# A change to a kernel

A Trainium2 kernel in Tile. Each change is traced through the code before it is run; then its result is given, and at the end why.

## The reference

~~~python
import jax, jax.numpy as jnp
from jax import lax
import numpy as np
D_MODEL = 1024
BATCH = 1
SEQ = 512
DEPTH = 2
N_MIXERS = 2
D_FF = 2816
FFN_RES = 0.5
CONV_WIDTH = 31
CONV_PAD = (CONV_WIDTH - 1) // 2
GLU_WIDTH = 2 * D_MODEL
HGRN_HEAD_DIM = 128
HGRN_HEADS = D_MODEL // HGRN_HEAD_DIM
HGRN_N_PROJ = 5
CHUNK = 64
EPS = 1e-6
N_CONV_LAYERS = (DEPTH + 1) // 2
N_HGRN_LAYERS = DEPTH // 2
kernel_name = "conformer_hgrn2_interleaved_encoder"
def rms_norm(x, g):
    xf = x.astype(jnp.float32)
    y = xf * lax.rsqrt(jnp.mean(jnp.square(xf), axis=-1, keepdims=True) + EPS)
    return (y * g).astype(x.dtype)
def layer_norm(x, g, b):
    xf = x.astype(jnp.float32)
    mu = jnp.mean(xf, axis=-1, keepdims=True)
    var = jnp.mean(jnp.square(xf - mu), axis=-1, keepdims=True)
    return ((xf - mu) * lax.rsqrt(var + EPS) * g + b).astype(x.dtype)
def swiglu(h, w13, w2):
    gate, up = jnp.split(h @ w13, 2, axis=-1)
    return (jax.nn.silu(gate) * up) @ w2
def conformer_conv(h, w_pw1, b_pw1, w_dw, b_dw, ln_g, ln_b, w_pw2, b_pw2):
    a, gate = jnp.split(h @ w_pw1 + b_pw1, 2, axis=-1)
    u = a * jax.nn.sigmoid(gate)
    u = lax.conv_general_dilated(
        u, w_dw[:, None, :].astype(u.dtype), window_strides=(1,),
        padding=[(CONV_PAD, CONV_PAD)],
        dimension_numbers=("NWC", "WIO", "NWC"),
        feature_group_count=D_MODEL) + b_dw
    u = layer_norm(u, ln_g, ln_b)
    return jax.nn.silu(u) @ w_pw2 + b_pw2
def chunk_gated_linear_recurrence(q, k, v, logf):
    B, S, H, DK = q.shape
    DV = v.shape[-1]
    nc = S // CHUNK
    def to_chunks(t):
        return t.reshape(B, nc, CHUNK, H, t.shape[-1]).transpose(1, 0, 3, 2, 4)
    causal_in_chunk = jnp.tril(jnp.ones((CHUNK, CHUNK), dtype=bool))[:, :, None]
    def step(state, xs):
        qc, kc, vc, lf = xs
        b = jnp.cumsum(lf, axis=2)
        diff = b[:, :, :, None, :] - b[:, :, None, :, :]
        decay = jnp.exp(jnp.where(causal_in_chunk, diff, -jnp.inf))
        scores = jnp.einsum("bhtk,bhsk,bhtsk->bhts", qc, kc, decay)
        o = (jnp.einsum("bhts,bhsv->bhtv", scores, vc)
             + jnp.einsum("bhtk,bhkv->bhtv", qc * jnp.exp(b), state))
        b_last = b[:, :, -1:, :]
        state = (jnp.exp(b_last)[:, :, 0, :, None] * state
                 + jnp.einsum("bhsk,bhsv->bhkv", kc * jnp.exp(b_last - b), vc))
        return state, o
    s0 = jnp.zeros((B, H, DK, DV), jnp.float32)
    _, outs = lax.scan(step, s0, (to_chunks(q), to_chunks(k), to_chunks(v), to_chunks(logf)))
    return outs.transpose(1, 0, 3, 2, 4).reshape(B, S, H, DV)
def hgrn2_bidirectional(h, w_in, lb_fwd, lb_bwd, gn_g, w_out):
    B, S, _ = h.shape
    H, DK = HGRN_HEADS, HGRN_HEAD_DIM
    proj = h @ w_in
    q, i, zf_f, zf_b, g = jnp.split(proj, HGRN_N_PROJ, axis=-1)
    q = jax.nn.silu(q.astype(jnp.float32)).reshape(B, S, H, DK)
    v = i.astype(jnp.float32).reshape(B, S, H, DK)
    def gates(zf, lb):
        z = zf.astype(jnp.float32).reshape(B, S, H, DK)
        lbh = lb.reshape(H, DK)
        logf = jnp.log(lbh + (1.0 - lbh) * jax.nn.sigmoid(z))
        k = (1.0 - lbh) * jax.nn.sigmoid(-z)
        return logf, k
    logf_f, k_f = gates(zf_f, lb_fwd)
    logf_b, k_b = gates(zf_b, lb_bwd)
    o_fwd = chunk_gated_linear_recurrence(q, k_f, v, logf_f)
    o_bwd = jnp.flip(chunk_gated_linear_recurrence(
        jnp.flip(q, 1), jnp.flip(k_b, 1), jnp.flip(v, 1), jnp.flip(logf_b, 1)), 1)
    o = o_fwd + o_bwd
    o = o * lax.rsqrt(jnp.mean(jnp.square(o), axis=-1, keepdims=True) + EPS)
    o = o * gn_g.reshape(H, DK) * jax.nn.silu(g.astype(jnp.float32)).reshape(B, S, H, DK)
    return o.reshape(B, S, D_MODEL).astype(h.dtype) @ w_out
def setup_inputs(seed: int = 0) -> dict:
    key = jax.random.key(seed)
    ks = jax.random.split(key, 20)
    D, F = D_MODEL, D_FF
    nrm = jax.random.normal
    f32 = jnp.float32
    return {
        "x": nrm(ks[0], (BATCH, SEQ, D), f32),
        "norm_g": 1.0 + 0.02 * nrm(ks[1], (DEPTH, 3, D), f32),
        "ffn_w13": nrm(ks[2], (DEPTH, 2, D, 2 * F), f32) * D ** -0.5,
        "ffn_w2": nrm(ks[3], (DEPTH, 2, F, D), f32) * F ** -0.5,
        "conv_w_pw1": nrm(ks[4], (N_CONV_LAYERS, D, GLU_WIDTH), f32) * D ** -0.5,
        "conv_b_pw1": 0.02 * nrm(ks[5], (N_CONV_LAYERS, GLU_WIDTH), f32),
        "conv_w_dw": nrm(ks[6], (N_CONV_LAYERS, CONV_WIDTH, D), f32) * CONV_WIDTH ** -0.5,
        "conv_b_dw": 0.02 * nrm(ks[7], (N_CONV_LAYERS, D), f32),
        "conv_ln_g": 1.0 + 0.02 * nrm(ks[8], (N_CONV_LAYERS, D), f32),
        "conv_ln_b": 0.02 * nrm(ks[9], (N_CONV_LAYERS, D), f32),
        "conv_w_pw2": nrm(ks[10], (N_CONV_LAYERS, D, D), f32) * D ** -0.5,
        "conv_b_pw2": 0.02 * nrm(ks[11], (N_CONV_LAYERS, D), f32),
        "hgrn_w_in": nrm(ks[12], (N_HGRN_LAYERS, D, HGRN_N_PROJ * D), f32) * D ** -0.5,
        "hgrn_lb": 0.1 * nrm(ks[13], (2, DEPTH, D), f32),
        "hgrn_gn_g": 1.0 + 0.02 * nrm(ks[14], (N_HGRN_LAYERS, D), f32),
        "hgrn_w_out": nrm(ks[15], (N_HGRN_LAYERS, D, D), f32) * D ** -0.5,
        "final_g": 1.0 + 0.02 * nrm(ks[16], (D,), f32),
    }
def reference(x, norm_g, ffn_w13, ffn_w2, conv_w_pw1, conv_b_pw1, conv_w_dw, conv_b_dw,
              conv_ln_g, conv_ln_b, conv_w_pw2, conv_b_pw2, hgrn_w_in, hgrn_lb,
              hgrn_gn_g, hgrn_w_out, final_g):
    lb_table = jnp.cumsum(jax.nn.softmax(hgrn_lb.astype(jnp.float32), axis=1), axis=1)
    lb_table = lb_table - lb_table[:, :1]
    for layer in range(DEPTH):
        x = x + FFN_RES * swiglu(rms_norm(x, norm_g[layer, 0]), ffn_w13[layer, 0], ffn_w2[layer, 0])
        h = rms_norm(x, norm_g[layer, 1])
        j = layer // N_MIXERS
        if layer % N_MIXERS == 0:
            mix = conformer_conv(h, conv_w_pw1[j], conv_b_pw1[j], conv_w_dw[j], conv_b_dw[j],
                                 conv_ln_g[j], conv_ln_b[j], conv_w_pw2[j], conv_b_pw2[j])
        else:
            mix = hgrn2_bidirectional(h, hgrn_w_in[j], lb_table[0, layer], lb_table[1, layer],
                                      hgrn_gn_g[j], hgrn_w_out[j])
        x = x + mix
        x = x + FFN_RES * swiglu(rms_norm(x, norm_g[layer, 2]), ffn_w13[layer, 1], ffn_w2[layer, 1])
    return rms_norm(x, final_g)
_drawn_inputs = setup_inputs
def setup_inputs(seed=0):
    import zlib
    import numpy as np
    out = dict(_drawn_inputs(seed))
    spreads = {}
    factors = {'conv_b_pw1': 3.354,
     'conv_ln_g': 3.911,
     'conv_ln_b': 3.812,
     'hgrn_lb': 8.0,
     'hgrn_gn_g': 24.34,
     'final_g': 8.182,
     'conv_b_pw2': 4.564}
    for name, (base, spread) in spreads.items():
        noise = np.random.default_rng([zlib.crc32(name.encode()), seed]).standard_normal(out[name].shape)
        drawn = base * np.exp(spread * noise) if base else spread * noise
        out[name] = __import__('jax').numpy.asarray(drawn.astype(out[name].dtype))
    for name, factor in factors.items():
        out[name] = (out[name] * factor).astype(out[name].dtype)
    return out
~~~

## The kernel

This version passes the check below. Parts that the changes do not touch are left out, as marked.

~~~python
# ... lines 1 to 3 stand in the diff
import concourse.tile as tile
from concourse import mybir
from concourse.masks import make_identity
from concourse._compat import with_exitstack
F32 = mybir.dt.float32
F32R = mybir.dt.float32r
I32 = mybir.dt.int32
U8 = mybir.dt.uint8
AF = mybir.ActivationFunctionType
ALU = mybir.AluOpType
P = 128
D = 1024
S = 512
KD = D // P
NFF = 2816 // P
HALF = NFF // 2
W = 31
PAD = 15
EPS = 1e-6
NH = 8
NOUT = 6
C_NORM = 0
C_FINAL = 48
C_BPW1 = 56
C_BDW = 72
C_LNG = 80
C_LNB = 88
C_BPW2 = 96
C_LB = 104
# ... lines 33 to 40 stand in the diff
    cst = ctx.enter_context(tc.tile_pool(name="cst", bufs=1))
    xp = ctx.enter_context(tc.tile_pool(name="xp", bufs=1))
    wp = ctx.enter_context(tc.tile_pool(name="wp", bufs=3))
    tp = ctx.enter_context(tc.tile_pool(name="tp", bufs=2))
    ps = ctx.enter_context(tc.tile_pool(name="ps", bufs=6, space=bass.MemoryType.PSUM))
    def psum(tag="mm"):
        return ps.tile([P, S], F32, name=tag, tag=tag, bufs=6 if tag == "mm" else 2)
    plan = []
    def plan_ffn(f):
        for half in range(2):
            for j in range(HALF):
                plan.append((w13[f, half * HALF + j], [1024, 1024]))
            for o in range(KD):
                plan.append((w2[f, half, o], [6 * P, 5 * P]))
    def plan_kout(i):
        for kp in range(4):
            plan.append((kout[i, kp], [768, 768]))
        plan.append((kout2[i], [1024, 1024]))
    plan_ffn(0)
    for j in range(KD):
        plan.append((pw1[j], [1024, 1024]))
# ... lines 62 to 69 left out
    for w_ in win_order:
        n = int(w_[1:])
        if w_[0] == "i":
            plan.append((win_i[n], [1024, 1024]))
        else:
            plan.append((win[n, 0 if w_[0] == "a" else 1], [1024, 1024]))
    plan_kout(1)
    plan_ffn(3)
    raws = {}
    parts = []
    for ci, (src, sizes) in enumerate(plan):
        off = 0
        for sz in sizes:
            parts.append((ci, off, sz))
            off += sz
    state = {"dma": 0, "split": 0, "use": 0}
    ready = {}
    def wdma(upto):
        while state["dma"] < min(upto, len(plan)):
            ci = state["dma"]
# ... lines 90 to 103 stand in the diff
            ci, off, sz = parts[i]
            wdma(ci + 1)
# ... lines 106 to 116 stand in the diff
        i = state["use"]
        wsplit(i + 1)
        state["use"] += 1
        return ready.pop(i)
    def wnext():
        wsplit(state["use"] + 1)
        ci = parts[min(state["split"], len(parts) - 1)][0]
        wdma(ci + 2)
    def mm3(o, wh, wl, ah, al, first, last):
        nc.tensor.matmul(o, lhsT=wh, rhs=ah, start=first, stop=False)
        nc.tensor.matmul(o, lhsT=wh, rhs=al, start=False, stop=False)
        nc.tensor.matmul(o, lhsT=wl, rhs=ah, start=False, stop=last)
    xs = [xp.tile([P, S], F32, name=f"x{k}", tag=f"x{k}") for k in range(KD)]
# ... lines 130 to 139 stand in the diff
        nc.gpsimd.dma_start(mf[:, :(b - a) * P], masks[:, a * P:b * P])
        nc.gpsimd.tensor_copy(msk[:, a:b, :].rearrange("p l t -> p (l t)"), mf[:, :(b - a) * P])
    ident = cst.tile([P, P], F32, name="ident")
    make_identity(nc, ident)
    ones = cst.tile([P, P], F32, name="ones")
    nc.gpsimd.memset(ones, 1.0)
    def col(c):
        return vec[:, c:c + 1]
    def rsqrt4(r, m, n=4):
        g = tp.tile([P, 4], I32, name="rg", tag="rg")
# ... lines 150 to 183 stand in the diff
            nc.scalar.activation(sq, xs[k], AF.Square)
            nc.gpsimd.tensor_tensor(norm["ss"], norm["ss"], sq, op=ALU.add)
    def norm_stats_pe():
        a = psum("aux")
        token_sum(norm["ss"], a)
        m = tp.tile([P, 4], F32, name="ms", tag="ms")
        nc.vector.tensor_scalar(m, a[:, 0:4], 1.0 / D, EPS, op0=ALU.mult, op1=ALU.add)
# ... lines 191 to 199 stand in the diff
    def rs():
        return norm["rs"]
    class Lead:
        def __init__(self):
            self.n = 0
            self.held = []
        def group(self):
            self.n += 1
            if self.n == 2:
                norm_stats_pe()
            if self.n == 3:
                norm_bc()
                for f in self.held:
                    f()
                self.held = []
        def evac(self, f):
            if self.n < 3:
                self.held.append(f)
            else:
                f()
    def proj(lead, a_hi, a_lo, hook=None):
        hi, lo = wget()
        o = psum()
        for k in range(KD):
            sl = slice(k * P, (k + 1) * P)
            mm3(o, hi[:, sl], lo[:, sl], a_hi[k], a_lo[k], k == 0, k == KD - 1)
            if hook is not None:
                hook()
# ... lines 228 to 241 stand in the diff
                    gl.append(l_)
                    def evac(pg=pg, pu=pu, h_=h_, l_=l_):
                        gs = tp.tile([P, S], F32, name="t0", tag="t0")
                        nc.vector.tensor_tensor(gs, pg, rs(), op=ALU.mult)
                        us = tp.tile([P, S], F32, name="t1", tag="t1")
                        nc.vector.tensor_tensor(us, pu, rs(), op=ALU.mult)
                        sg = tp.tile([P, S], F32, name="t2", tag="t2")
                        nc.scalar.activation(sg, gs, AF.Silu)
                        nc.vector.tensor_tensor(us, us, sg, op=ALU.mult)
                        nc.scalar.copy(h_, us)
                        nc.vector.tensor_tensor(l_, us, h_.bitcast(F32), op=ALU.subtract)
                    lead.evac(evac)
                for o in range(KD):
                    p = psum()
                    for k in range(HALF):
                        if k in (0, 6):
                            hi, lo = wget()
                            base = k
                        sl = slice((k - base) * P, (k - base + 1) * P)
                        mm3(p, hi[:, sl], lo[:, sl], gh[k], gl[k], k == 0, k == HALF - 1)
                        if k == 5:
                            wnext()
                    wnext()
                    nc.vector.scalar_tensor_tensor(xs[o], p, 0.5, xs[o], op0=ALU.mult, op1=ALU.add)
                    if half == 1:
                        next_prep(o)
    def k_outer(a_hi, a_lo, evac, hook=None):
        acc = [psum() for _ in range(NOUT)]
        for kp in range(4):
            ws = []
            if kp < 3:
                for kk in range(2):
                    k = 2 * kp + kk
                    hi, lo = wget()
                    for o in range(NOUT):
                        sl = slice(o * P, (o + 1) * P)
                        mm3(acc[o], hi[:, sl], lo[:, sl], a_hi[k], a_lo[k], k == 0, False)
                        if hook is not None:
                            hook()
                    wnext()
            else:
                ws = [wget(), wget()]
                for o in range(NOUT):
                    sl = slice(o * P, (o + 1) * P)
                    for kk in range(2):
                        k = 2 * kp + kk
                        mm3(acc[o], ws[kk][0][:, sl], ws[kk][1][:, sl], a_hi[k], a_lo[k], False, kk == 1)
                    if o == 0:
                        wnext()
                    evac(o, acc[o])
        for o in range(NOUT, KD):
            hi, lo = wget()
            p = psum()
            for k in range(KD):
                sl = slice(k * P, (k + 1) * P)
                mm3(p, hi[:, sl], lo[:, sl], a_hi[k], a_lo[k], k == 0, k == KD - 1)
            wnext()
            evac(o, p)
# ... lines 300 to 315 stand in the diff
                nc.scalar.activation(sg, tg, AF.Sigmoid, bias=col(C_BPW1 + 8 + j))
                nc.vector.tensor_tensor(ta, pa, rs(), op=ALU.mult)
                nc.vector.scalar_tensor_tensor(u[:, PAD:PAD + S], ta, col(C_BPW1 + j), sg,
                                               op0=ALU.add, op1=ALU.mult)
# ... lines 320 to 393 stand in the diff
                nc.vector.scalar_tensor_tensor(xs[o], p, col(C_BPW2 + o), xs[o], op0=ALU.add, op1=ALU.add)
                next_prep(o)
            k_outer(yh, yl, pw2_evac)
    def hgrn(next_prep):
        lead = Lead()
        with tc.tile_pool(name="hp", bufs=1) as hp:
            onh = [hp.tile([P, S], F32R, name=f"onh{k}", tag=f"onh{k}") for k in range(NH)]
            onl = [hp.tile([P, S], F32R, name=f"onl{k}", tag=f"onl{k}") for k in range(NH)]
            lb = hp.tile([P, 16], F32, name="lb")
            lb1 = hp.tile([P, 16], F32, name="lb1")
            e0 = tp.tile([P, 16], F32, name="e0", tag="e0")
            e1 = tp.tile([P, 16], F32, name="e1", tag="e1")
            mx = tp.tile([P, 16], F32, name="mx", tag="mx")
            l0 = vec[:, C_LB:C_LB + 16]
            l1 = vec[:, C_LB + 16:C_LB + 32]
            nc.vector.tensor_tensor(mx, l0, l1, op=ALU.max)
            nc.vector.tensor_tensor(e0, l0, mx, op=ALU.subtract)
            nc.vector.tensor_tensor(e1, l1, mx, op=ALU.subtract)
            nc.scalar.activation(e0, e0, AF.Exp)
            nc.scalar.activation(e1, e1, AF.Exp)
            nc.vector.tensor_tensor(mx, e0, e1, op=ALU.add)
# ... lines 415 to 417 left out
            nc.vector.tensor_tensor(e1, e0, e1, op=ALU.add)
            nc.vector.tensor_tensor(lb, e1, e0, op=ALU.subtract)
            nc.vector.tensor_scalar(lb1, lb, -1.0, 1.0, op0=ALU.mult, op1=ALU.add)
            vt = {}
            T = {}
            def v_proj(g, hook=None):
                v = hp.tile([P, 4, S], F32, name="v", tag="v")
                acc = [psum() for _ in range(4)]
                for part in range(4):
                    hi, lo = wget()
                    for c in range(4):
                        for kk in range(2):
                            k = part * 2 + kk
                            ts_ = slice(c * P, (c + 1) * P)
                            sl = slice(kk * S, (kk + 1) * S)
                            nc.tensor.matmul(acc[c], lhsT=xh[k][:, ts_], rhs=hi[:, sl], start=k == 0, stop=False)
                            nc.tensor.matmul(acc[c], lhsT=xh[k][:, ts_], rhs=lo[:, sl], start=False, stop=False)
                            nc.tensor.matmul(acc[c], lhsT=xl[k][:, ts_], rhs=hi[:, sl], start=False, stop=k == KD - 1)
                            if hook is not None:
                                hook()
                    lead.group()
                    wnext()
                for c in range(4):
                    nc.scalar.activation(v[:, c, :], acc[c], AF.Copy, scale=norm["r4"][:, c:c + 1])
                vt[g] = v
            def q_evac(h, p):
                qs = tp.tile([P, S], F32, name="t0", tag="t0")
                sg = tp.tile([P, S], F32, name="t1", tag="t1")
                q = hp.tile([P, S], F32, name="q", tag="q")
                nc.vector.tensor_tensor(qs, p, rs(), op=ALU.mult)
# ... lines 448 to 456 left out
                zs = tp.tile([P, S], F32, name="t0", tag="t0")
# ... lines 458 to 469 left out
                gs = tp.tile([P, S], F32, name="t0", tag="t0")
# ... lines 471 to 484 left out
            def head(h):
# ... lines 486 to 492 left out
                for c in range(4):
                    sl = slice(c * P, (c + 1) * P)
# ... lines 495 to 511 left out
                while hl <= 128:
# ... lines 513 to 521 left out
                    nb = S // hl
# ... lines 523 to 528 left out
                    if hl == 1:
                        nc.vector.tensor_tensor(nt[:, 0:2, :], ends(0), ends(1), op=ALU.mult)
                        nc.scalar.copy(nt[:, 2, :], nt[:, 0, :])
# ... lines 532 to 534 left out
                    if hl == 1:
                        kf, kb = k[:, 0, :], k[:, 1, :]
                        n2 = S // 2
                        def half(a, o):
                            return bass.AP(a.tensor, a.offset + o, [list(a.ap[0]), [2, n2]])
                        ff, fb = f[:, 1, :], f[:, 0, :]
                        nc.vector.tensor_tensor(vq, vq, tot_view(tot, 1, 1, nb - 1), op=ALU.mult)
                        nc.vector.tensor_tensor(half(kf, 0), half(kf, 0), half(ff, 1), op=ALU.mult)
                        nc.vector.tensor_tensor(half(kb, 1), half(kb, 1), half(fb, 0), op=ALU.mult)
                    else:
                        nc.vector.tensor_tensor(vq, vq, tot_view(tot, hl, 1, nb - 1), op=ALU.mult)
                        nc.vector.tensor_tensor(vk, vk, tot_view(tot, hl, nb + 1, nb - 1), op=ALU.mult)
                    tot = nt
                    s3 = sp.rearrange("p (c t) -> p c t", c=4)
                    if hl < 128:
                        ma = msk[:, lev, :]
                        mb = bass.AP(ma.tensor, ma.offset, [list(ma.ap[0]), [0, 4], [1, P]])
                        nc.vector.copy_predicated(adiag, mb, s3)
                    else:
                        nc.scalar.copy(adst(P, [[2 * S + 2 * P, 2], [3 * P, 2], [1, P]]),
# ... lines 555 to 559 left out
                    yield
                for g in range(2):
                    sp = psum("aux")
# ... lines 563 to 566 left out
                    nc.scalar.copy(adst(256 if g == 0 else 2 * S, [[S, 2], [1, 256]]),
                                   sp.rearrange("p (a t) -> p a t", a=2))
                    yield
                v = vt[h // 4]
                po = psum("aux")
                hs = slice((h % 4) * P, (h % 4 + 1) * P)
                for c in range(4):
                    nc.tensor.matmul(po, lhsT=v[:, c, hs], rhs=A[:, c, :], start=c == 0, stop=c == 3)
                sq = tp.tile([P, S], F32, name="sq", tag="sq", bufs=2)
                nc.scalar.activation(sq, po, AF.Square)
                og = hp.tile([P, S], F32, name="og", tag="og", bufs=1)
                nc.vector.scalar_tensor_tensor(og, po, col(C_GN + h), gg, op0=ALU.mult, op1=ALU.mult)
                yield
                a = psum("aux")
                token_sum(sq, a)
                m = tp.tile([P, 4], F32, name="ms", tag="msh")
# ... lines 583 to 592 stand in the diff
                yield
# ... lines 594 to 611 stand in the diff
                q_evac(h, pq)
                pz = proj(lead, xh, xl, hook2)
                z_evac(h, 0, pz)
                pz = proj(lead, xh, xl, hook2)
                z_evac(h, 1, pz)
                pg = proj(lead, xh, xl, hook2)
                drain()
                g_evac(h, pg)
                cur[0] = head(h)
                if h == 4:
                    v_proj(1)
            def o_evac(o, p):
                drain()
                nc.vector.tensor_tensor(xs[o], p, xs[o], op=ALU.add)
                next_prep(o)
# ... lines 627 to 650 stand in the diff
        a = np.asarray(a).reshape(-1, KD, P)
        return a.transpose(2, 0, 1).reshape(P, -1)
    lb = np.asarray(hgrn_lb).transpose(1, 0, 2)
    wdw = np.asarray(conv_w_dw)[0].reshape(W, KD, P).transpose(2, 1, 0).reshape(P, KD * W)
    vecs = np.concatenate([cols(norm_g), cols(final_g), cols(conv_b_pw1), cols(conv_b_dw), cols(conv_ln_g),
                           cols(conv_ln_b), cols(conv_b_pw2), cols(lb), cols(hgrn_gn_g), wdw], axis=1)
    s, t = np.meshgrid(np.arange(P), np.arange(P), indexing="ij")
    masks = np.zeros((P, 7, P), np.float32)
    for l in range(7):
        masks[:, l] = (s ^ t) >> l == 1
    w13 = np.asarray(ffn_w13).reshape(4, KD, P, 2, NFF, P).transpose(0, 4, 2, 3, 1, 5).reshape(4, NFF, P, 2 * D)
    w2 = np.asarray(ffn_w2).reshape(4, 2, HALF, P, KD, P).transpose(0, 1, 4, 3, 2, 5).reshape(4, 2, KD, P, HALF * P)
    pw1 = np.asarray(conv_w_pw1)[0].reshape(KD, P, 2, KD, P).transpose(3, 1, 2, 0, 4).reshape(KD, P, 2 * D)
    kw = np.stack([np.asarray(conv_w_pw2)[0], np.asarray(hgrn_w_out)[0]]).reshape(2, 4, 2, P, KD, P)
    kout = kw[:, :, :, :, :NOUT].transpose(0, 1, 3, 2, 4, 5).reshape(2, 4, P, 2 * NOUT * P)
    kout2 = kw.reshape(2, KD, P, KD, P)[:, :, :, NOUT:].transpose(0, 2, 3, 1, 4).reshape(2, P, 2 * D)
    wi = np.asarray(hgrn_w_in)[0].reshape(KD, P, 5, NH, P)
    win = wi[:, :, [0, 2, 3, 4]].reshape(KD, P, 2, 2, NH, P).transpose(4, 2, 1, 3, 0, 5).reshape(NH, 2, P, 2 * D)
    win_i = np.asarray(hgrn_w_in)[0][:, D:2 * D].reshape(2, 4, P, 2, S).transpose(3, 0, 2, 1, 4)
    win_i = win_i.reshape(4, P, 2 * D)
    xT = np.asarray(x)[0].T.reshape(KD, P, S)
    arrays = dict(xT=xT, vecs=vecs, masks=masks.reshape(P, 7 * P), w13=w13, w2=w2, pw1=pw1, kout=kout, kout2=kout2,
                  win=win, win_i=win_i)
    return {k: np.ascontiguousarray(v) for k, v in arrays.items()}
def kernel(**inputs):
    import concourse.bacc as _bacc
    import concourse.tile as _tile
    from concourse.bass_utils import run_bass_kernel_spmd as _run
# ... lines 679 to 684 left out
    out = nc.dram_tensor("out_0_dram", (KD, P, S), F32, kind="ExternalOutput").ap()
# ... lines 686 to 689 left out
    return np.ascontiguousarray(got.reshape(D, S).T).reshape(1, S, D)
~~~

## The check

Each version is built for the chip and then run in the instruction-level simulator with its race detector on. The run must end, and the outputs must be finite and agree with the reference within bounds. A version can fail by a data race, a semaphore race, a deadlock, NaN or inf, wrong values, a read of memory that it has not written, or a refusal by the build. The simulator fills memory that was never written with NaN and refuses most reads of bytes that still belong to an earlier tile. Tile gives a tile its slot at its first write; tiles of one tag take their slots in the order in which the code first writes them, while other ready work may be reordered; a deadlock over slots is found when the kernel is built.

## Change 1, to the kernel above

~~~diff
--- before.py
+++ after.py
@@ -1,3 +1,4 @@
+from collections import deque
 from contextlib import ExitStack
 import numpy as np
 import concourse.bass as bass
@@ -33,8 +34,9 @@
 C_GN = 136
 C_WDW = 144
 NVEC = C_WDW + W * KD
-N_PE = [6, 6, 6, 6, 6, 6, 10, 16]
-N_GP = [9, 9, 9, 9, 9, 9, 8, 4]
+N_PE = [4, 4, 6, 6, 6, 4, 9, 19]
+N_GP = [9, 8, 11, 11, 12, 9, 7, 8]
+HK = [8, 4, 15, 1]
 @with_exitstack
 def tile_encoder(ctx: ExitStack, tc: tile.TileContext, xT, vecs, masks, w13, w2, pw1, kout, kout2, win, win_i, out):
     nc = tc.nc
@@ -90,14 +92,12 @@
             src, sizes = plan[ci]
             n = sum(sizes)
             t = wp.tile([P, 2048], F32, name="wraw", tag="wraw", bufs=3)
-            if ci < 2:
-                q = n // 4
-                for i in range(4):
-                    nc.sync.dma_start(t[:, i * q:(i + 1) * q], src[:, i * q:(i + 1) * q])
-            else:
-                nc.sync.dma_start(t[:, :n], src)
+            nc.sync.dma_start(t[:, :n], src)
             raws[ci] = t
             state["dma"] += 1
+    def split(hi, lo, raw, off, a, b):
+        nc.scalar.copy(hi[:, a:b], raw[:, off + a:off + b])
+        nc.vector.tensor_tensor(lo[:, a:b], raw[:, off + a:off + b], hi[:, a:b].bitcast(F32), op=ALU.subtract)
     def wsplit(upto):
         while state["split"] < min(upto, len(parts)):
             i = state["split"]
@@ -106,11 +106,7 @@
             hi = wp.tile([P, D], F32R, name="whi", tag="whi", bufs=3)
             lo = wp.tile([P, D], F32R, name="wlo", tag="wlo", bufs=3)
             raw = raws[ci]
-            step = sz // 4 if i < 2 else sz
-            for a in range(0, sz, step):
-                nc.scalar.copy(hi[:, a:a + step], raw[:, off + a:off + a + step])
-                nc.vector.tensor_tensor(lo[:, a:a + step], raw[:, off + a:off + a + step],
-                                        hi[:, a:a + step].bitcast(F32), op=ALU.subtract)
+            split(hi, lo, raw, off, 0, sz)
             ready[i] = (hi, lo)
             state["split"] += 1
     def wget():
@@ -130,10 +126,18 @@
     xh = [xp.tile([P, S], F32R, name=f"xh{k}", tag=f"xh{k}") for k in range(KD)]
     xl = [xp.tile([P, S], F32R, name=f"xl{k}", tag=f"xl{k}") for k in range(KD)]
     vec = cst.tile([P, NVEC], F32, name="vec")
-    nc.scalar.dma_start(vec, vecs)
-    for k in range(KD):
-        nc.scalar.dma_start(xs[k], xT[k])
+    raw0 = wp.tile([P, 2048], F32, name="wraw", tag="wraw", bufs=3)
+    raws[0] = raw0
+    nc.sync.dma_start(vec[:, :KD], vecs[:, :KD])
+    for k in range(0, KD, 2):
+        src = plan[0][0].rearrange("p (g c) -> p g c", g=2)[:, :, k * P:(k + 2) * P]
+        nc.sync.dma_start(xs[k], xT[k])
+        nc.sync.dma_start(raw0.rearrange("p (g c) -> p g c", g=2)[:, :, k * P:(k + 2) * P], src)
+        nc.sync.dma_start(xs[k + 1], xT[k + 1])
+    state["dma"] = 1
     wdma(2)
+    nc.sync.dma_start(vec[:, KD:], vecs[:, KD:])
+    wdma(3)
     msk = cst.tile([P, 7, P], U8, name="msk")
     for a, b in ((0, 4), (4, 7)):
         mf = tp.tile([P, S], F32, name="t0", tag="t0")
@@ -150,34 +154,36 @@
         t = tp.tile([P, 4], F32, name="rt", tag="rt")
         nc.vector.tensor_scalar(g, m.bitcast(I32), 1, None, op0=ALU.logical_shift_right)
         nc.vector.tensor_scalar(r.bitcast(I32), g, -1, 0x5F3759DF, op0=ALU.mult, op1=ALU.add)
-        for _ in range(4):
-            nc.vector.tensor_tensor(t, r, r, op=ALU.mult)
-            nc.vector.tensor_tensor(t, t, m, op=ALU.mult)
-            nc.vector.tensor_scalar(t, t, -0.5, 1.5, op0=ALU.mult, op1=ALU.add)
-            nc.vector.tensor_tensor(r, r, t, op=ALU.mult)
+        u = tp.tile([P, 4], F32, name="ru", tag="ru")
+        nc.vector.tensor_tensor(t, r, r, op=ALU.mult)
+        nc.vector.tensor_tensor(t, t, m, op=ALU.mult)
+        nc.vector.tensor_scalar(u, t, 0.375, -1.25, op0=ALU.mult, op1=ALU.add)
+        nc.vector.tensor_tensor(u, u, t, op=ALU.mult)
+        nc.vector.scalar_tensor_tensor(r, u, 1.875, r, op0=ALU.add, op1=ALU.mult)
+        nc.vector.tensor_tensor(t, r, r, op=ALU.mult)
+        nc.vector.scalar_tensor_tensor(t, t, -0.5, m, op0=ALU.mult, op1=ALU.mult)
+        nc.vector.scalar_tensor_tensor(r, t, 1.5, r, op0=ALU.add, op1=ALU.mult)
     def token_sum(src, dst, base=0):
         for c in range(4):
             nc.tensor.matmul(dst[:, base + c:base + c + 1], lhsT=src[:, c * P:(c + 1) * P], rhs=ones[:, 0:1],
                              start=True, stop=True)
-    def diag4(r):
-        dg = tp.tile([P, 4, P], F32, name="dg", tag="dg", bufs=1)
+    def bcast(r):
+        b = psum("aux")
         for c in range(4):
-            nc.vector.tensor_scalar(dg[:, c, :], ident, r[:, c:c + 1], None, op0=ALU.mult)
-        return dg
-    def bcast(dg):
-        b = psum("aux")
-        nc.tensor.matmul(b, lhsT=ones, rhs=dg.rearrange("p c j -> p (c j)"), start=True, stop=True)
+            nc.tensor.matmul(b[:, c * P:(c + 1) * P], lhsT=r[:, c:c + 1].broadcast_to([P, P]), rhs=ident,
+                             start=True, stop=True)
         return b
     norm = {}
     def norm_prep(k, gc):
-        if k == 0:
-            norm["ss"] = tp.tile([P, S], F32, name="ss", tag="ss", bufs=1)
+        norm_split(k, gc)
+        norm_sq(k)
+    def norm_split(k, gc):
         nc.scalar.activation(xh[k], xs[k], AF.Copy, scale=col(gc + k))
         nc.vector.scalar_tensor_tensor(xl[k], xs[k], col(gc + k), xh[k].bitcast(F32),
                                        op0=ALU.mult, op1=ALU.subtract)
-        norm_sq(k)
     def norm_sq(k):
         if k == 0:
+            norm["ss"] = tp.tile([P, S], F32, name="ss", tag="ss", bufs=1)
             nc.scalar.activation(norm["ss"], xs[k], AF.Square)
         else:
             sq = tp.tile([P, S], F32, name="sq", tag="sq", bufs=2)
@@ -191,9 +197,8 @@
         r = tp.tile([P, 4], F32, name="r4", tag="r4")
         rsqrt4(r, m)
         norm["r4"] = r
-        norm["dg"] = diag4(r)
     def norm_bc():
-        b = bcast(norm["dg"])
+        b = bcast(norm["r4"])
         rs = tp.tile([P, S], F32, name="rs", tag="rs", bufs=1)
         nc.scalar.copy(rs, b)
         norm["rs"] = rs
@@ -228,14 +233,35 @@
         lead.group()
         wnext()
         return o
-    def ffn(next_prep):
+    def first_pair(lead):
+        pg, pu = psum(), psum()
+        ws = [[wp.tile([P, D], F32R, name=n, tag=n, bufs=3) for n in ("whi", "wlo")] for _ in range(2)]
+        for k in range(KD):
+            norm_split(k, C_NORM)
+            if k % 2 == 0:
+                for g in range(2):
+                    split(*ws[g], raws[0], g * D, k * P, (k + 2) * P)
+            sl = slice(k * P, (k + 1) * P)
+            for g, o in ((0, pg), (1, pu)):
+                mm3(o, ws[g][0][:, sl], ws[g][1][:, sl], xh[k], xl[k], k == 0, k == KD - 1)
+        state["split"] = state["use"] = 2
+        wsplit(3)
+        for k in range(KD):
+            norm_sq(k)
+        lead.group()
+        wnext()
+        return pg, pu
+    def ffn(next_prep, first=None):
         lead = Lead()
         with tc.tile_pool(name="gp", bufs=1) as gp:
             for half in range(2):
                 gh, gl = [], []
                 for j in range(HALF):
-                    pg = proj(lead, xh, xl)
-                    pu = proj(lead, xh, xl)
+                    if first is not None and half == 0 and j == 0:
+                        pg, pu = first(lead)
+                    else:
+                        pg = proj(lead, xh, xl)
+                        pu = proj(lead, xh, xl)
                     h_ = gp.tile([P, S], F32R, name=f"gh{j}", tag=f"gh{j}")
                     l_ = gp.tile([P, S], F32R, name=f"gl{j}", tag=f"gl{j}")
                     gh.append(h_)
@@ -300,16 +326,19 @@
     def conv(next_prep):
         lead = Lead()
         with tc.tile_pool(name="cp", bufs=1) as cp:
-            yh = [cp.tile([P, S], F32R, name=f"yh{k}", tag=f"yh{k}") for k in range(KD)]
+            yh = [None] * KD
             yl = [cp.tile([P, S], F32R, name=f"yl{k}", tag=f"yl{k}") for k in range(KD)]
             us, vs = {}, {}
             csb = cp.tile([P, S], F32, name="csb", tag="csb")
             st8 = cp.tile([P, 8], F32, name="st8", tag="st8")
+            mu = cp.tile([P, 4], F32, name="mu", tag="mu")
+            s1 = cp.tile([P, S], F32, name="s1", tag="s1")
+            s2 = cp.tile([P, S], F32, name="s2", tag="s2")
             def evac(j, pa, pg):
                 ta = tp.tile([P, S], F32, name="t0", tag="t0")
                 tg = tp.tile([P, S], F32, name="t1", tag="t1")
                 sg = tp.tile([P, S], F32, name="t2", tag="t2")
-                u = cp.tile([P, S + 2 * PAD], F32, name="u", tag="u", bufs=3)
+                u = cp.tile([P, S + 2 * PAD], F32, name="u", tag="u", bufs=4)
                 nc.gpsimd.memset(u[:, 0:PAD], 0.0)
                 nc.gpsimd.memset(u[:, PAD + S:], 0.0)
                 nc.vector.tensor_tensor(tg, pg, rs(), op=ALU.mult)
@@ -320,74 +349,145 @@
                 us[j] = u
             def wcol(j, t):
                 return col(C_WDW + j * W + t)
-            def taps(j):
+            todo_p, todo_d, todo_g, later = deque(), deque(), deque(), deque()
+            c_known, waiting = [], []
+            def queue_taps(j):
                 u = us.pop(j)
                 npe, ngp = N_PE[j], N_GP[j]
-                p = psum("aux")
-                for t in range(npe):
-                    dw = cp.tile([P, P], F32, name="dw", tag="dw", bufs=4)
+                p = psum()
+                ga = cp.tile([P, S], F32, name="ga", tag="ga", bufs=4)
+                v = cp.tile([P, S], F32, name=f"v{j}", tag=f"v{j}")
+                vs[j] = v
+                left = {"g": ngp}
+                last = j == KD - 1
+                acc = cp.tile([P, S], F32, name="acc", tag="acc") if last else p
+                on_d = [lambda t=t: tap_d(t) for t in range(npe + ngp, W)]
+                def tap_p(t):
+                    dw = cp.tile([P, P], F32, name="dw", tag="dw", bufs=8)
                     nc.scalar.activation(dw, ident, AF.Copy, scale=wcol(j, t))
-                    nc.tensor.matmul(p, lhsT=dw, rhs=u[:, t:t + S], start=t == 0, stop=t == npe - 1)
-                ga = None
-                for t in range(npe, npe + ngp):
-                    if ga is None:
-                        ga = cp.tile([P, S], F32, name="ga", tag="ga", bufs=2)
-                        nc.scalar.activation(ga, u[:, t:t + S], AF.Identity, scale=wcol(j, t),
-                                             bias=col(C_BDW + j))
+                    def f():
+                        nc.tensor.matmul(p, lhsT=dw, rhs=u[:, t:t + S], start=t == 0, stop=t == npe - 1)
+                        if t == npe - 1 and not last:
+                            todo_d.append(deque(on_d + [total]))
+                    return f
+                def tap_d(t):
+                    if last and t == npe + ngp:
+                        nc.scalar.activation(acc, u[:, t:t + S], AF.Copy, scale=wcol(j, t))
                     else:
-                        pr = cp.tile([P, S], F32, name="pr", tag="pr", bufs=3)
+                        nc.vector.scalar_tensor_tensor(acc, u[:, t:t + S], wcol(j, t), acc, op0=ALU.mult, op1=ALU.add)
+                def tap_g(t):
+                    if t == npe:
+                        nc.scalar.activation(ga, u[:, t:t + S], AF.Identity, scale=wcol(j, t), bias=col(C_BDW + j))
+                    else:
+                        pr = cp.tile([P, S], F32, name="pr", tag="pr", bufs=6)
                         nc.scalar.activation(pr, u[:, t:t + S], AF.Copy, scale=wcol(j, t))
                         nc.gpsimd.tensor_tensor(ga, ga, pr, op=ALU.add)
-                for t in range(npe + ngp, W):
-                    nc.vector.scalar_tensor_tensor(p, u[:, t:t + S], wcol(j, t), p, op0=ALU.mult, op1=ALU.add)
-                v = cp.tile([P, S], F32, name=f"v{j}", tag=f"v{j}")
-                nc.vector.tensor_tensor(v, p, ga, op=ALU.add)
-                vs[j] = v
-                if j == 0:
-                    c = psum("aux")
-                    nc.tensor.matmul(c, lhsT=ones, rhs=v, start=True, stop=True)
-                    nc.scalar.mul(csb, c, 1.0 / P)
+                    left["g"] -= 1
+                def less_c():
+                    nc.gpsimd.tensor_tensor(ga, ga, csb, op=ALU.subtract)
+                    left["g"] -= 1
+                def total():
+                    if j > 0 and not c_known:
+                        while todo_d[0]:
+                            todo_d[0].popleft()()
+                    while left["g"]:
+                        todo_g.popleft()()
+                    if last:
+                        nc.vector.tensor_tensor(ga, ga, acc, op=ALU.add)
+                        while todo_p:
+                            todo_p.popleft()()
+                    nc.vector.tensor_tensor(v, p, ga, op=ALU.add)
+                    if j == 0:
+                        c_known.append(True)
+                        todo_g.extend(waiting)
+                        c = psum("aux")
+                        nc.tensor.matmul(c, lhsT=ones, rhs=v, start=True, stop=True)
+                        nc.scalar.mul(csb, c, 1.0 / P)
+                        nc.vector.tensor_tensor(v, v, csb, op=ALU.subtract)
+                    later.append(j)
+                for t in range(npe):
+                    todo_p.append(tap_p(t))
+                for t in range(npe, npe + ngp):
+                    todo_g.append(lambda t=t: tap_g(t))
+                if j > 0:
+                    left["g"] += 1
+                    (todo_g if c_known else waiting).append(less_c)
+                if last:
+                    todo_d.append(deque(on_d + [total]))
             def stats(j):
                 v = vs[j]
-                nc.gpsimd.tensor_tensor(v, v, csb, op=ALU.subtract)
+                if j == 0:
+                    nc.scalar.copy(s1, v)
+                    nc.scalar.activation(s2, v, AF.Square)
+                    return
                 sq = tp.tile([P, S], F32, name="sq", tag="sq", bufs=2)
                 nc.scalar.activation(sq, v, AF.Square)
-                a = psum("aux")
-                token_sum(v, a, 0)
-                token_sum(sq, a, 4)
-                if j == 0:
+                if j < KD - 1:
+                    nc.gpsimd.tensor_tensor(s1, s1, v, op=ALU.add)
+                    nc.gpsimd.tensor_tensor(s2, s2, sq, op=ALU.add)
+                else:
+                    a, b = psum("aux"), psum()
+                    token_sum(s1, a, 0)
+                    token_sum(s2, a, 4)
                     nc.vector.tensor_copy(st8, a[:, 0:8])
+                    token_sum(v, b, 0)
+                    nc.vector.tensor_tensor(mu, st8[:, 0:4], b[:, 0:4], op=ALU.add)
+                    b = psum("aux")
+                    token_sum(sq, b, 0)
+                    nc.vector.tensor_tensor(st8[:, 4:8], st8[:, 4:8], b[:, 0:4], op=ALU.add)
+            turn = [0]
+            def hook():
+                turn[0] += 1
+                i = turn[0] % 16
+                if later and i == HK[2]:
+                    stats(later.popleft())
+                if todo_p and i >= HK[0]:
+                    todo_p.popleft()()
+                if todo_g and i % HK[1]:
+                    todo_g.popleft()()
+                for _ in range(HK[3]):
+                    if todo_d:
+                        q = todo_d[turn[0] % min(2, len(todo_d))]
+                        if q:
+                            q.popleft()()
+                        if not q:
+                            todo_d.remove(q)
+            for j in range(KD):
+                pa = proj(lead, xh, xl, hook)
+                pg = proj(lead, xh, xl, hook)
+                def done(j=j, pa=pa, pg=pg):
+                    evac(j, pa, pg)
+                    queue_taps(j)
+                lead.evac(done)
+            turn[0] = 5
+            while todo_p or todo_d or todo_g:
+                hook()
+                if turn[0] % 16 == 0:
+                    turn[0] += 5
+            while later:
+                stats(later.popleft())
+            m = tp.tile([P, 4], F32, name="ms", tag="ms")
+            r = tp.tile([P, 4], F32, name="r4", tag="r4")
+            nc.vector.tensor_scalar(mu, mu, -1.0 / D, None, op0=ALU.mult)
+            nb = bcast(mu)
+            nbs = cp.tile([P, S], F32, name="nbs", tag="csb")
+            nc.scalar.copy(nbs, nb)
+            nc.vector.tensor_tensor(m, mu, mu, op=ALU.mult)
+            nc.vector.tensor_scalar(m, m, -EPS, None, op0=ALU.add)
+            nc.vector.scalar_tensor_tensor(m, st8[:, 4:8], 1.0 / D, m, op0=ALU.mult, op1=ALU.subtract)
+            rsqrt4(r, m)
+            rb = bcast(r)
+            for k in range(KD):
+                if k < KD // 2:
+                    nc.vector.tensor_tensor(vs[k], nb, vs[k], op=ALU.add)
                 else:
-                    nc.vector.tensor_tensor(st8, st8, a[:, 0:8], op=ALU.add)
-            for j in range(KD):
-                pa = proj(lead, xh, xl)
-                pg = proj(lead, xh, xl)
-                lead.evac(lambda j=j, pa=pa, pg=pg: evac(j, pa, pg))
-                if j >= 2:
-                    taps(j - 2) if j == 2 else None
-                    taps(j - 1)
-                if j >= 3:
-                    stats(j - 3)
-            taps(KD - 1)
-            for j in range(KD - 3, KD):
-                stats(j)
-            m = tp.tile([P, 4], F32, name="ms", tag="ms")
-            mu = tp.tile([P, 4], F32, name="mu", tag="mu")
-            r = tp.tile([P, 4], F32, name="r4", tag="r4")
-            nc.vector.tensor_scalar(st8, st8, 1.0 / D, None, op0=ALU.mult)
-            nc.vector.tensor_tensor(mu, st8[:, 0:4], st8[:, 0:4], op=ALU.mult)
-            nc.vector.tensor_tensor(m, st8[:, 4:8], mu, op=ALU.subtract)
-            nc.vector.tensor_scalar(m, m, 0.0, EPS, op0=ALU.max, op1=ALU.add)
-            rsqrt4(r, m)
-            nc.vector.scalar_tensor_tensor(mu, st8[:, 0:4], -1.0, r, op0=ALU.mult, op1=ALU.mult)
-            rb = bcast(diag4(r))
-            nb = bcast(diag4(mu))
+                    nc.gpsimd.tensor_tensor(vs[k], nbs, vs[k], op=ALU.add)
             for k in range(KD):
                 z = tp.tile([P, S], F32, name="t0", tag="t0")
                 y = tp.tile([P, S], F32, name="t1", tag="t1")
                 nc.vector.tensor_tensor(z, rb, vs[k], op=ALU.mult)
-                nc.vector.tensor_tensor(z, nb, z, op=ALU.add)
                 nc.scalar.activation(y, z, AF.Silu, scale=col(C_LNG + k), bias=col(C_LNB + k))
+                yh[k] = cp.tile([P, S], F32R, name=f"yh{k}", tag=f"v{k}")
                 nc.scalar.copy(yh[k], y)
                 nc.vector.tensor_tensor(yl[k], y, yh[k].bitcast(F32), op=ALU.subtract)
             def pw2_evac(o, p):
@@ -583,10 +683,8 @@
                 nc.vector.tensor_scalar(m, a[:, 0:4], 1.0 / P, EPS, op0=ALU.mult, op1=ALU.add)
                 r = tp.tile([P, 4], F32, name="r4", tag="r4h")
                 rsqrt4(r, m)
-                dg = diag4(r)
-                yield
-                yield
-                b = bcast(dg)
+                yield 6
+                b = bcast(r)
                 nc.vector.tensor_tensor(og, b, og, op=ALU.mult)
                 nc.scalar.copy(onh[h], og)
                 nc.vector.tensor_tensor(onl[h], og, onh[h].bitcast(F32), op=ALU.subtract)
@@ -594,18 +692,17 @@
             cur = [None]
             cnt = [0]
             def step():
-                if cur[0] is not None:
-                    if next(cur[0], "end") == "end":
-                        cur[0] = None
+                n = next(cur[0], "end")
+                if n == "end":
+                    cur[0] = None
+                cnt[0] = n if isinstance(n, int) else 2
             def drain():
                 while cur[0] is not None:
                     step()
             def hook2():
-                cnt[0] += 1
-                if cnt[0] % 2 == 0:
+                cnt[0] -= 1
+                if cur[0] is not None and cnt[0] <= 0:
                     step()
-            def hook1():
-                step()
             v_proj(0)
             for h in range(NH):
                 pq = proj(lead, xh, xl, hook2)
@@ -627,24 +724,35 @@
             k_outer(onh, onl, o_evac, hook2)
     def prep_for(i):
         return lambda o: norm_prep(o, C_NORM + 8 * i)
-    def prep_final(o):
-        if o == 0:
-            norm["ss"] = tp.tile([P, S], F32, name="ss", tag="ss", bufs=1)
-        norm_sq(o)
-    for k in range(KD):
-        norm_prep(k, C_NORM)
-    ffn(prep_for(1))
+    ffn(prep_for(1), first_pair)
     conv(prep_for(2))
     ffn(prep_for(3))
     ffn(prep_for(4))
     hgrn(prep_for(5))
-    ffn(prep_final)
-    norm_stats_pe()
-    norm_bc()
-    for k in range(KD):
-        y = tp.tile([P, S], F32, name="t0", tag="t0")
-        nc.vector.scalar_tensor_tensor(y, xs[k], col(C_FINAL + k), rs(), op0=ALU.mult, op1=ALU.mult)
-        nc.sync.dma_start(out[k], y)
+    with tc.tile_pool(name="fp", bufs=1) as fp:
+        ys = [fp.tile([P, S], F32, name=f"y{k}", tag=f"y{k}") for k in range(KD)]
+        m = fp.tile([P, 4], F32, name="mf")
+        r = fp.tile([P, 4], F32, name="rf")
+        last = fp.tile([P, S], F32, name="last")
+        def prep_final(o):
+            if o < KD - 1:
+                norm_sq(o)
+            else:
+                nc.scalar.activation(last, xs[o], AF.Square)
+            if o == KD - 1:
+                a = psum("aux")
+                token_sum(norm["ss"], a)
+                nc.vector.tensor_scalar(m, a[:, 0:4], 1.0 / D, EPS, op0=ALU.mult, op1=ALU.add)
+            nc.scalar.activation(ys[o], xs[o], AF.Copy, scale=col(C_FINAL + o))
+        ffn(prep_final)
+        a = psum("aux")
+        token_sum(last, a)
+        nc.vector.scalar_tensor_tensor(m, a[:, 0:4], 1.0 / D, m, op0=ALU.mult, op1=ALU.add)
+        rsqrt4(r, m)
+        b = bcast(r)
+        for k in range(KD):
+            nc.vector.tensor_tensor(ys[k], b, ys[k], op=ALU.mult)
+            (nc.sync if k % 2 == 0 else nc.scalar).dma_start(out[k], ys[k])
 def _layout(x, norm_g, ffn_w13, ffn_w2, conv_w_pw1, conv_b_pw1, conv_w_dw, conv_b_dw, conv_ln_g, conv_ln_b,
             conv_w_pw2, conv_b_pw2, hgrn_w_in, hgrn_lb, hgrn_gn_g, hgrn_w_out, final_g):
     def cols(a):
~~~

### Trace

**Step 1: the hunks.**
- Import `deque`; new `N_PE`, `N_GP`, `HK = [8, 4, 15, 1]`.
- `wdma` issues one DMA per chunk; `split` is factored out; the preamble loads `raw0`, `xs` and `vec` piecewise, all on the sync queue.
- `rsqrt4` becomes one cubic step plus one Newton step, with a new tag `ru`. `bcast` is now four matmuls with a broadcast column against `ident`, and `diag4` goes.
- `norm_prep` is split into `norm_split` and `norm_sq`. `first_pair` fuses the first two projections with the input split.
- Conv: `yh` moves to the tags `v{k}`. New `mu`, `s1`, `s2`, `acc`; `u` 4 slots, `dw` 8, `ga` 4, `pr` 6. Taps go into queues drained by `hook`, and tap sums move to PSUM tag `mm`. LayerNorm statistics accumulate in `s1`/`s2`.
- HGRN: `yield 6` and a countdown in `hook2`. Tail: pool `fp`, incremental final norm.

**Step 2: preamble and `first_pair`.** Does `raw0` receive both 1024-wide halves before `split` reads them? For k = 0, 2, 4, 6 the view `(g c)` with g=2 loads columns k·128 to (k+2)·128 of each half. `split(*ws[g], raws[0], g * D, k * P, (k + 2) * P)` reads exactly those ranges. `vec[:, :KD]` covers `C_NORM + k` for k below 8, and the rest follows before later use. `raws[0]` is set and `state["dma"] = 1`, so `wdma(2)` starts at chunk 1. `state["split"] = state["use"] = 2` matches the two parts of chunk 0. `ss` is created in `norm_sq(0)`. One `lead.group()` replaces two, so `norm_stats_pe` runs at pg of j=1 and `norm_bc` at its pu. At that point pg0, pu0, pg1, pu1 are live: 4 of 6 banks.

**Step 3: `rsqrt4` and `bcast`.** With t = m·r², the factor 1.875 − 1.25t + 0.375t² is the third-order step, built as u = (0.375t − 1.25)·t, then (u + 1.875)·r. A Newton step follows, so fp32 accuracy is plausible. `bcast` with all stationary columns equal to r gives r[t] at column t on every output partition, which is the required broadcast. The four matmuls write disjoint columns with start set, and none accumulates later, so the cleared bits do no harm (the Trainium skill, PSUM: only bits are cleared, not data).

**Step 4: conv slots.** `todo_p.append(tap_p(t))` runs the ACT write of `dw` at queue time, 9 for j=6 and 19 for j=7, against 8 slots. Can this lock? The ninth `dw` waits for the matmul `f` that reads the first. That matmul depends only on its `dw`, `u` and `p`, none of which needs the ninth, so ready work continues. For `mm`, at most three tap sums overlap pa and pg (for example p2, p3, p4 near turn 88), which is within 6.

SBUF during conv: about 73 KiB for `cp`, 48 for `xp`, 48 for `wp`, about 4 for `cst` and 21 for `tp`; roughly 194 against about 208 KiB.

`yh[k]` takes slot `v{k}` only after `z` has read `vs[k]`, and `nbs` takes `csb` after its last subtraction.

**Step 5: the queues by hand, first trips.** `proj` calls `hook` 8 times, so each j has 16 turns, j=0 being 1..16. Because of `Lead`, `queue_taps(0)` runs after pa of j=1 (turn 24). The PE taps of j=0 run at turns 25..28, and its deque (18 taps and `total`) is appended at 28. One item is popped per turn, alternating over the first two deques.
- j=1 is appended at 43; `total(0)` comes at 50, setting `c_known` before any other total. The forced drain of `todo_d[0]` is never needed.
- `total(1)` is at 72, `total(2)` at 84.

`while left["g"]` always finds its items, since the own taps and `less_c` are all in `todo_g` by then.

**Step 6: middle trips.** The deque of j=3 enters at 77 and `total(3)` is at 98. That of j=4 enters at 93 and `total(4)` is at 112. That of j=5 enters at 107 with 19 items: 107, 109, 111, then 113..128, so `total(5)` is at 128. Stats run at i=15: turn 63 takes 0, then 79, 95, 111, 127 take 1 to 4. `later` is then [5].

**Step 7: the last trip.** `N_PE[6]` is 9. During j=7, `todo_p and i >= HK[0]` holds for i = 8..15, which is 8 pops, at turns 120..127. The ninth PE tap of j=6 is left, so `todo_d.append(deque(on_d + [total]))` for j=6 has not run. Then `queue_taps(7)` appends its own deque at once through `if last:`. It holds taps 27..30 and `total`, 5 items.

With `turn[0] = 5`:
- turns 6, 7: two items of j=7;
- turn 8: the ninth PE tap appends the 16 items of j=6, giving [q7, q6]; index 0 pops the third item of q7;
- turn 9: q6; turn 10: fourth of q7; turn 11: q6;
- turn 12: `total(7)`.

Does `total(7)` force j=6 to finish? It drains `todo_g` and `todo_p`, but not q6. So `later.append(7)` precedes `later.append(6)`.

**Step 8: does that order matter?** Turn 15 runs `stats(5)`. q6 has used 9, 11, 13..16, six items; the turn count jumps to 21, and 22..31 use the other ten. At turn 31 the hook first executes `stats(later.popleft())`, which is `stats(7)`, and only later in that hook `total(6)`.

`stats(7)` takes the `else` branch: `token_sum(s1, a, 0)` and `token_sum(s2, a, 4)` sum blocks 0 to 5, then v7 and its square are added. `stats(6)` runs afterwards in `while later:` and adds into `s1` and `s2`, which nothing reads again. `mu` and `st8` therefore lack block 6 but are still divided by D = 1024.

Would a slip of one or two turns rescue it? If q5 lingered, q7 would still end after 5 of its turns while q6 needs 16, so 7 still precedes 6.

**Step 9: size and remaining places.** Missing one block of eight lowers the variance by about an eighth, so the normalised values grow by about 7 percent, ahead of Silu with gains near 3.9. All values remain finite, and Tile orders `stats(6)`'s write after `stats(7)`'s read, so it is no race. HGRN's `step` is only reached with `cur[0]` set. The tail sums seven blocks in `ss` at o=7, then adds `last`, correctly.

**Step 10: weighing.** The only fault found is fixed by Python queue order, so it holds on every schedule: the LayerNorm statistics omit channel block 6. The slot waits on `dw` are the next riskiest, and they close. The forecast is a finished run with finite but wrong outputs.

Verdict before the run: it gives wrong values (chance of passing: 7 in 100).

### Result

The version gave wrong values.

~~~text
output 0 (1, 512, 1024): relative error 3.567e-02 (under 2e-2 is asked for); farthest at (0, 348, 204): -3.0384013652801514 for -5.081313610076904
~~~

## Trying a fix

Steps 7 and 8 found it: `stats(7)` reads `s1` and `s2` before `stats(6)` adds block 6, so the variance is short and output 0 differs by 3.567e-02 against the bound 2e-2, at (0, 348, 204) most. A repair can run block 7's statistics last.

~~~diff
--- before.py
+++ after.py
@@ -440,5 +440,5 @@
                 turn[0] += 1
                 i = turn[0] % 16
-                if later and i == HK[2]:
+                if later and later[0] < KD - 1 and i == HK[2]:
                     stats(later.popleft())
                 if todo_p and i >= HK[0]:
@@ -465,6 +465,6 @@
                 if turn[0] % 16 == 0:
                     turn[0] += 5
-            while later:
-                stats(later.popleft())
+            for j in sorted(later):
+                stats(j)
             m = tp.tile([P, 4], F32, name="ms", tag="ms")
             r = tp.tile([P, 4], F32, name="r4", tag="r4")
~~~

The hook now leaves block 7 alone, and the sorted loop runs `stats(6)` before `stats(7)`, so both sums hold blocks 0 to 6 when read. No tile, tap or count changes; the two `aux` banks and the free `mm` banks suffice, since all tap sums are finished by then. A second numerical fault hidden behind this one is the remaining risk, and it looks small. Chance of passing: 93 in 100.

The patched version passed the check.

The pass bears out that block 6 was the missing one; the patched version was not run on a chip. The patch cures the fault: with 7 at the head, turn 31 pops nothing, and the sorted loop runs 6, then 7. It gives up only the earlier issue of block 7's statistics. No run tested either hunk alone, but by the code both are needed. Finishing block 6 inside `total(7)` would also do.

## Why change 1 failed

The rule comes from the code: `stats(7)` reads the running sums, so it must follow every other `stats`. Before the change `for j in range(KD - 3, KD): stats(j)` fixed the order, and each `stats` after the first added its own sums into `st8`, so no block was left out. A chip would run the same emitted instructions and get the same wrong sums.

The trace in hindsight. Steps 7 and 8 decided it, by the real cause, with false counts.
- Step 4: "p2, p3, p4 near turn 88" is false. p2 is read last at 86; the three are p1, p2, p3 at 72.
- Step 5: "`total(2)` at 84" is 86.
- Step 6: `total(3)` "at 98" is 100 and `total(4)` "at 112" is 114. "`total(5)` is at 128" is false: 18 of 19 items are gone by then, so `later` is empty, not "[5]".
- Step 7: "turns 6, 7: two items of j=7" is false: turn 6 runs `total(5)`. So turn 8 pops the second item of q7, not "the third", and turn 10 the third, not the "fourth". "turn 12: `total(7)`" is turn 14.
- Step 8: "six items" by turn 16 are five (9, 11, 13, 15, 16), and eleven follow at 22 to 32, so `total(6)` is at 32, not in turn 31's hook.

The completed run settles the `dw` slot doubt of step 4, and the pass of the patched version leaves no second fault that the check sees.

To carry over. When a change defers work into queues drained by a hook, run the counters by hand to the end and check that the closure which finalises a running sum runs after every other contributor's, above all where the last item is queued without waiting for the one before it.
